# A change to a kernel

A Trainium2 kernel in raw Bass for eight cores. Each change is traced through the code before it is run; then its result is given, and at the end why.

## The inputs

From the reference program:

~~~python
D_MODEL = 1024
BATCH = 2
SEQ = 8192
DEPTH = 1
HEAD_DIM = 64
N_Q_HEADS = D_MODEL // HEAD_DIM
N_KV_HEADS = N_Q_HEADS // 8
GROUP = N_Q_HEADS // N_KV_HEADS
WINDOW = 128
BLOCK = 128
ATTN_WIDTH = N_Q_HEADS * HEAD_DIM
KV_WIDTH = N_KV_HEADS * HEAD_DIM
CONV_WIDTH = D_MODEL
CONV_K = 3
N_BRANCH = 2
D_FF = -(-8 * D_MODEL // (3 * 256)) * 256
IN_WIDTH = ATTN_WIDTH + 2 * KV_WIDTH + 3 * CONV_WIDTH + N_BRANCH * D_MODEL
N_MOD = 6
EPS = 1e-6
kernel_name = "hybrid_swa_sink_shortconv_gated_merge_adaln_block"
def setup_inputs(seed: int = 0) -> dict:
    key = jax.random.key(seed)
    ks = jax.random.split(key, 16)
    f32 = jnp.float32
    nrm = lambda k, shape, s: jax.random.normal(k, shape, f32) * s
    return {
        "x": nrm(ks[0], (BATCH, SEQ, D_MODEL), 1.0),
        "c": nrm(ks[1], (BATCH, D_MODEL), 1.0),
        "w_ada": nrm(ks[2], (DEPTH, D_MODEL, N_MOD * D_MODEL), D_MODEL ** -0.5),
        "b_ada": nrm(ks[3], (DEPTH, N_MOD * D_MODEL), 0.02),
        "g_mix": 1.0 + nrm(ks[4], (DEPTH, D_MODEL), 0.02),
        "w_in": nrm(ks[5], (DEPTH, D_MODEL, IN_WIDTH), D_MODEL ** -0.5),
        "b_in": nrm(ks[6], (DEPTH, IN_WIDTH), 0.02),
        "sinks": nrm(ks[7], (DEPTH, N_Q_HEADS), 0.5),
        "conv_w": nrm(ks[8], (DEPTH, CONV_K, CONV_WIDTH), CONV_K ** -0.5),
        "w_out": nrm(ks[9], (DEPTH, D_MODEL, D_MODEL), D_MODEL ** -0.5),
        "g_ffn": 1.0 + nrm(ks[10], (DEPTH, D_MODEL), 0.02),
        "w_ffn_in": nrm(ks[11], (DEPTH, D_MODEL, 2 * D_FF), D_MODEL ** -0.5),
        "w_ffn_out": nrm(ks[12], (DEPTH, D_FF, D_MODEL), D_FF ** -0.5),
        "g_final": 1.0 + nrm(ks[13], (D_MODEL,), 0.02),
    }
~~~

## The kernel

This version passes the check below. Parts that the changes do not touch are left out, as marked.

~~~python
import contextlib
import numpy as np
import concourse.bass as bass
import concourse.mybir as mybir
from concourse.bass_utils import run_bass_kernel_spmd
F32 = mybir.dt.float32
BF16 = mybir.dt.bfloat16
AF = mybir.ActivationFunctionType
ALU = mybir.AluOpType
AX = mybir.AxisListType
D = 1024
NT = 2048
NTH = NT + 128
DFF = 2816
NFC = 22
FGROUPS = [list(range(0, 8)), list(range(8, 15)), list(range(15, 22))]
NZ = 50
EPS = 1e-6
NCORES = 8
CW = 410
NCST = 163
class Op:
    __slots__ = ("eng", "fns", "deps", "cost", "prio", "dma", "nbytes", "idx", "sem", "value", "need",
                 "start", "end", "clock", "left", "users", "lat")
class Prog:
    ENGS = ("pe", "act", "dve", "pool", "sp")
    WINDOW = 0.25
    def __init__(self):
        self.ops = []
        self.segs = {}
        self.prio = 0.0
        self.sem_prev = {}
        self.last = {}
    def _touch(self, space, lo, hi):
        segs = self.segs.setdefault(space, [])
        out = []
# ... lines 37 to 75 left out
        return out
    def op(self, eng, fns, reads=(), writes=(), cost=0.3, dma=None, nbytes=0, prio=None, after=(), lat=0.0):
        o = Op()
        o.eng, o.cost, o.dma, o.nbytes, o.lat = eng, cost, dma, nbytes, lat
        o.fns = fns if isinstance(fns, list) else [fns]
        o.idx = len(self.ops)
        o.prio = self.prio if prio is None else prio
        o.deps = {}
        o.need = False
        for iv in reads:
            for s in self._touch(*iv):
                if s[2] is not None:
                    o.deps[s[2].idx] = "raw"
                s[3].append(o)
        for iv in writes:
            for s in self._touch(*iv):
                if s[2] is not None:
                    o.deps.setdefault(s[2].idx, "waw")
                for rd in s[3]:
                    if rd is not o:
                        o.deps.setdefault(rd.idx, "war")
                s[2] = o
                s[3] = []
        for p in after:
            o.deps.setdefault(p.idx, "raw")
        if dma is not None:
            if dma in self.sem_prev:
                o.deps[self.sem_prev[dma].idx] = "raw"
            self.sem_prev[dma] = o
        o.deps.pop(o.idx, None)
        self.last[eng] = o
        self.ops.append(o)
        return o
# ... lines 109 to 171 left out
    def link(self):
        ops = self.ops
        for o in ops:
            for d, kind in o.deps.items():
                p = ops[d]
                if p.dma is None and o.dma is None and p.eng == o.eng and (p.eng == "pe" or kind == "war"):
                    continue
                p.need = True
        cnt = {e: 0 for e in self.ENGS}
        dcnt = {}
        for e in self.ENGS:
            for o in self.order[e]:
                if o.dma is not None:
                    dcnt[o.dma] = dcnt.get(o.dma, 0) + 16
                    o.sem, o.value = o.dma, dcnt[o.dma]
                else:
                    if o.need:
                        cnt[e] += 1
                    o.sem, o.value = e, cnt[e]
        self.dma_cnt = dcnt
        known = {e: {} for e in self.ENGS}
        ptr = {e: 0 for e in self.ENGS}
        placed = set()
        waits = {}
        total = len(ops)
        while len(placed) < total:
            moved = False
            for e in self.ENGS:
                while ptr[e] < len(self.order[e]):
                    o = self.order[e][ptr[e]]
                    if any(d not in placed for d in o.deps):
                        break
                    k = known[e]
                    need = []
                    for d, kind in o.deps.items():
                        p = ops[d]
                        if p.dma is None and o.dma is None and p.eng == e and (e == "pe" or kind == "war"):
                            continue
                        need.append(p)
                    need.sort(key=lambda p: -p.end)
                    ws = {}
                    for p in need:
                        if k.get(p.sem, 0) >= p.value:
                            continue
                        ws[p.sem] = max(ws.get(p.sem, 0), p.value)
                        for s, v in p.clock.items():
                            if k.get(s, 0) < v:
                                k[s] = v
                        k[p.sem] = max(k.get(p.sem, 0), p.value)
                    waits[o.idx] = ws
                    o.clock = dict(k)
                    placed.add(o.idx)
                    ptr[e] += 1
                    moved = True
            if not moved:
                raise RuntimeError("the order cannot run")
        self.waits = waits
# ... lines 229 to 239 left out
class Buf:
    def __init__(self, nc, name, offset, n, dt):
        self.t = nc.alloc_sbuf_tensor_at(name, [128, n], dt, offset=offset)
        self.at, self.n = offset, n
        self.es = 4 if dt == F32 else 2
    def __getitem__(self, ab):
        a, b = ab
        return self.t[:, a:b]
    def iv(self, a=0, b=None):
        b = self.n if b is None else b
        return ("s", self.at + a * self.es, self.at + b * self.es)
def act_us(n, ptr=1):
    return 0.17 + 0.09 * ptr + n * 0.000833
def dve_us(n, rate=1.0, psum=False):
    return (0.21 if psum else 0.17) + n * 0.00104 / rate
def pool_us(n):
    return 0.15 + n * 0.0023
MM = 0.2158
def build_program():
    nc = bass.Bass("TRN2", target_bir_lowering=False)
    P = Prog()
    def din(name, shape):
        return nc.dram_tensor(name, list(shape), F32, kind="ExternalInput").ap()
# ... lines 263 to 272 left out
    mscr_d = nc.dram_tensor("mscr", [4, 4, 1024], F32, kind="Internal").ap()
    out_d = nc.dram_tensor("out", [4, 128, 4096], F32, kind="ExternalOutput").ap()
    base = 16512
    A_X = base
    A_H = A_X + 65536
    A_MG = A_H + 34816
    A_K = A_MG + 32768
    A_V = A_K + 4352
    A_WS = A_V + 4352
    A_AT = A_WS + 16384
    A_C = A_AT + 48384
    def buf(name, at, n, dt):
        return Buf(nc, name, at, n, dt)
    X = buf("xres", A_X, 16384, F32)
    H = buf("h", A_H, 8 * NTH, BF16)
    MG = buf("mg", A_MG, 16384, BF16)
    KT = buf("kT", A_K, NTH, BF16)
    VS = buf("vS", A_V, NTH, BF16)
    WS = buf("ws", A_WS, 8192, BF16)
    QT = buf("qT", A_AT, 2048, BF16)
    U = buf("u", A_AT + 4096, 2052, F32)
    CV = buf("cv", A_AT + 12320, 2048, F32)
    TA = buf("ta", A_AT + 20512, 2048, F32)
    CX = buf("cx", A_AT + 28704, 820, F32)
    TG = buf("tg", A_AT + 32000, 1024, F32)
    RD = buf("rden", A_AT + 36096, 512, F32)
    NR = buf("nrm", A_AT + 38144, 768, F32)
    PT = buf("pT", A_AT + 41216, 3072, BF16)
    VT = buf("vT", A_AT + 47360, 512, BF16)
    XH = buf("xh", A_AT, 1024, F32)
    XN0 = buf("xn0", A_AT + 12320, 4096, BF16)
    XNH = buf("xnH", A_AT + 20512, 1024, BF16)
    XN = buf("xn", A_MG + 4096, 4096, BF16)
    XN1 = buf("xn1", A_AT + 28704, 4096, BF16)
    WA = [buf("wadaA", A_MG, 8192, BF16), buf("wadaB", A_MG + 16384, 8192, BF16)]
    MROW = buf("mrow", A_X, 1024, F32)
    FS = buf("fws", A_AT + 12320, 8192, BF16)
    SQ = buf("sq", A_AT + 28704, 1536, F32)
    ACC = buf("acc", A_AT, 1024, F32)
    RS = buf("rs", A_AT + 4096, 2048, F32)
    SG = buf("sg", A_AT + 41216, 1536, BF16)
    FO = buf("fwo", A_WS, 8192, BF16)
# ... lines 315 to 317 left out
    places = {}
    for name, n, dt in (("cst", NCST, F32), ("mask", 896, BF16), ("onesf", 128, F32), ("onesb", 64, BF16),
                        ("scf", 8, F32), ("scb", 8, BF16), ("screp", 256, BF16), ("esink", 8, F32), ("hb", NZ, F32),
                        ("modc", 48, F32), ("a1", 8, F32), ("a2", 8, F32), ("ga1", 8, F32), ("eps", 1, F32),
                        ("mc4", 128, F32), ("ss", 20, F32), ("rstd", 20, F32), ("ident", 128, BF16)):
        places[name] = buf(name, at, n, dt)
        at += (n * (4 if dt == F32 else 2) + 31) // 32 * 32
    assert at <= 229344, at
    CST, MASK, ONESF, ONESB = places["cst"], places["mask"], places["onesf"], places["onesb"]
    SCF, SCB, SCREP, ESINK, HB = places["scf"], places["scb"], places["screp"], places["esink"], places["hb"]
    MODC, A1, A2, GA1, EPSC, MC4 = places["modc"], places["a1"], places["a2"], places["ga1"], places["eps"], places["mc4"]
    SS, RSTD, IDENT = places["ss"], places["rstd"], places["ident"]
    O_C, O_BADA, O_GMIX, O_GFFN, O_GFIN, O_BIN, O_SINK, O_CONV, O_FLAG = 0, 8, 56, 64, 72, 80, 130, 138, 162
    def cst(o, n=1):
        return CST[o, o + n]
    cst_iv = CST.iv()
    es = contextlib.ExitStack()
    with es:
        psum = es.enter_context(nc.psum_tensor("psum", [128, 4096], F32))
        def bank(b, n=1):
            return psum[:, b * 512:(b + n) * 512]
        def pv_(b, n=1):
            return ("p", b, b + n)
        banks = [0, 1, 2, 3]
        rot = [0]
        def nb():
            rot[0] += 1
            return banks[rot[0] % len(banks)]
        def h_iv(col, n):
            return [H.iv(k * NTH + col, k * NTH + col + n) for k in range(8)]
        def hk(k, col, n):
            return H[k * NTH + col, k * NTH + col + n]
        h3 = H.t[:].rearrange("p (k t) -> p k t", k=8)
        P.prio = 0
        P.op("sp", lambda e: e.dma_start(out=CST.t[:], in_=cst_d), writes=[cst_iv], dma="d_cst", cost=0.1, nbytes=83000)
        P.op("pool", lambda e: e.dma_start(out=IDENT.t[:], in_=msk_d[:, 896:1024]), writes=[IDENT.iv()], dma="d_id", cost=0.6, nbytes=65536)
        def load_x(tt, src, after=(), only=None):
            last = None
            for q in range(2) if only is None else (only,):
                a = tt * 4096 + q * 2048
                last = P.op("sp", lambda e, a=a, q=q: e.dma_start(out=X[a, a + 2048], in_=src[tt, :, q * 2048:(q + 1) * 2048]),
                     writes=[X.iv(a, a + 2048)], dma=f"d_x{tt}{q}", cost=0.1, nbytes=1048576, after=after)
            return last
        load_x(0, xtok_d)
        P.op("sp", lambda e: e.dma_start(out=XH.t[:], in_=xhalo_d), writes=[XH.iv()], dma="d_xh", cost=0.1, nbytes=524288)
        load_x(1, xtok_d)
        def load_wada(v, st, parts=4, after=(), only=None):
            w = 8192 // parts
            out = []
            for q in range(parts) if only is None else (only,):
                out.append(P.op("pool", lambda e, q=q: e.dma_start(out=st[q * w, (q + 1) * w], in_=wada_d[v, :, q * w:(q + 1) * w]),
                                writes=[st.iv(q * w, (q + 1) * w)], dma=f"d_wa{st.at}_{q}", cost=0.7, nbytes=4194304 // parts, after=after))
            return out
        load_wada(1, WA[0])
# ... lines 372 to 375 left out
        for co in range(8):
            zsrc[NZ + co] = (wout_d, co)
        zloaded = set()
        def load_z(zi, after=()):
            if zi in zloaded or zi not in zsrc:
                return
            zloaded.add(zi)
            src, i = zsrc[zi]
            s = zi % 8
            P.op("pool", lambda e: e.dma_start(out=WS[s * 1024, (s + 1) * 1024], in_=src[i]),
                 writes=[WS.iv(s * 1024, (s + 1) * 1024)], dma=f"d_ws{s}", cost=0.6, nbytes=524288, after=after)
        for zi in range(8):
            load_z(zi)
        P.op("pool", lambda e: e.dma_start(out=MASK.t[:], in_=msk_d[:, 0:896]), writes=[MASK.iv()], dma="d_msk", cost=0.6, nbytes=458752)
        x2 = load_x(2, xtok_d, after=(P.sem_prev["d_ws4"],))
        load_x(3, xtok_d, after=(x2,))
        P.op("dve", lambda e: e.memset(EPSC.t[:], EPS), writes=[EPSC.iv()], cost=0.1)
        P.op("dve", lambda e: e.memset(ONESF.t[:], 1.0), writes=[ONESF.iv()], cost=0.2)
        P.op("dve", lambda e: e.memset(ONESB.t[:], 1.0), writes=[ONESB.iv()], cost=0.2)
        P.op("act", lambda e: e.activation(out=SCF.t[:], in_=cst(O_C, 8), func=AF.Silu), reads=[cst_iv], writes=[SCF.iv()], cost=1.5)
        P.op("dve", lambda e: e.tensor_copy(out=SCB.t[:], in_=SCF.t[:]), reads=[SCF.iv()], writes=[SCB.iv()], cost=0.17)
        P.op("dve", lambda e: e.tensor_copy(out=SCREP.t[:].rearrange("p (k n) -> p k n", k=8),
                                            in_=SCF.t[:].rearrange("p (k o) -> p k o", o=1).to_broadcast([128, 8, 32])),
             reads=[SCF.iv()], writes=[SCREP.iv()], cost=0.5)
        P.op("dve", lambda e: e.tensor_scalar(out=HB.t[:], in0=cst(O_BIN, NZ), scalar1=0.5, scalar2=None, op0=ALU.mult),
             reads=[cst_iv], writes=[HB.iv()], cost=0.2)
        P.op("act", lambda e: e.activation(out=ESINK.t[:], in_=cst(O_SINK, 8), func=AF.Exp), reads=[cst_iv], writes=[ESINK.iv()], cost=1.5)
        def rstd_of(total, n, sd, slack, b, in_psum):
            P.op("pe", [lambda e: e.matmul(bank(b)[:, 0:n], lhsT=ONESF.t[:], rhs=total[0][total[1], total[1] + n], start=True, stop=True)],
                 reads=[ONESF.iv(), total[0].iv(total[1], total[1] + n)], writes=[pv_(b)], cost=4 * n / 2400 + 0.2, lat=slack)
            d, o = sd
            P.op("act", lambda e: e.activation(out=d[o, o + n], in_=bank(b)[:, 0:n], func=AF.Sqrt, bias=EPSC.t[:], scale=1.0 / D),
                 reads=[pv_(b), EPSC.iv()], writes=[d.iv(o, o + n)], cost=act_us(n))
            P.op("dve", lambda e: e.reciprocal(out=bank(b)[:, 0:n] if in_psum else d[o + n, o + 2 * n], in_=d[o, o + n]),
                 reads=[d.iv(o, o + n)], writes=[pv_(b)] if in_psum else [d.iv(o + n, o + 2 * n)], cost=0.1 + n * 0.0066)
        def stats(src, a, nblk, s0, out, engs=("act",)):
            for i in range(nblk):
                if engs[i % len(engs)] == "dve":
                    P.op("dve", lambda e, i=i: e.scalar_tensor_tensor(out=out[i * 1024, (i + 1) * 1024], in0=src[a + i * 1024, a + (i + 1) * 1024],
                                                                      scalar=1.0, in1=src[a + i * 1024, a + (i + 1) * 1024], op0=ALU.mult,
                                                                      op1=ALU.mult, accum_out=SS[s0 + i, s0 + i + 1]),
                         reads=[src.iv(a + i * 1024, a + (i + 1) * 1024)],
                         writes=[out.iv(i * 1024, (i + 1) * 1024), SS.iv(s0 + i, s0 + i + 1)], cost=1.3)
                    continue
                P.op("act", lambda e, i=i: e.activation(out=out[i * 1024, (i + 1) * 1024], in_=src[a + i * 1024, a + (i + 1) * 1024],
                                                        func=AF.Square, accum_out=SS[s0 + i, s0 + i + 1]),
                     reads=[src.iv(a + i * 1024, a + (i + 1) * 1024)], writes=[out.iv(i * 1024, (i + 1) * 1024), SS.iv(s0 + i, s0 + i + 1)],
                     cost=1.24)
        def roots(s0, n):
            P.op("act", lambda e: e.activation(out=RSTD[s0, s0 + n], in_=SS[s0, s0 + n], func=AF.Sqrt, bias=EPSC.t[:], scale=1.0 / D),
                 reads=[SS.iv(s0, s0 + n), EPSC.iv()], writes=[RSTD.iv(s0, s0 + n)], cost=1.6)
            P.op("dve", lambda e: e.reciprocal(out=RSTD[s0, s0 + n], in_=RSTD[s0, s0 + n]),
                 reads=[RSTD.iv(s0, s0 + n)], writes=[RSTD.iv(s0, s0 + n)], cost=0.16)
        def scale(src, a, nblk, s0, out, engs):
            for i in range(nblk):
                io = dict(reads=[src.iv(a + i * 1024, a + (i + 1) * 1024), RSTD.iv(s0 + i, s0 + i + 1)],
                          writes=[out.iv(i * 1024, (i + 1) * 1024)])
                if engs[i] == "act":
                    P.op("act", lambda e, i=i: e.activation(out=out[i * 1024, (i + 1) * 1024], in_=src[a + i * 1024, a + (i + 1) * 1024],
                                                            func=AF.Copy, scale=RSTD[s0 + i, s0 + i + 1]), cost=1.15, **io)
                else:
                    P.op("dve", lambda e, i=i: e.tensor_scalar(out=out[i * 1024, (i + 1) * 1024], in0=src[a + i * 1024, a + (i + 1) * 1024],
                                                               scalar1=RSTD[s0 + i, s0 + i + 1], scalar2=None, op0=ALU.mult), cost=0.75, **io)
        def turn(xn, nblk, hcol, bks, engs, only=None):
            n = nblk * 128
            per = 1024 // n
            for g in range(8 // per) if only is None else only:
                b = bks[g] if bks else nb()
                tp = bank(b).bitcast(BF16)
                P.op("pe", [lambda e, j=j, i=i, g=g, tp=tp: e.transpose(tp[:, j * n + i * 128:j * n + (i + 1) * 128],
                                                                 xn[i * 1024 + (g * per + j) * 128, i * 1024 + (g * per + j + 1) * 128],
                                                                 IDENT.t[:]) for j in range(per) for i in range(nblk)],
                     reads=[xn.iv(), IDENT.iv()], writes=[pv_(b)], cost=0.105 * per * nblk)
                for j in range(per):
                    k = g * per + j
                    io = dict(reads=[pv_(b), A1.iv(), MODC.iv(0, 8)], writes=[H.iv(k * NTH + hcol, k * NTH + hcol + n)])
                    src = tp[:, j * n:(j + 1) * n]
                    if engs[g % len(engs)] == "act":
                        P.op("act", lambda e, k=k, src=src: e.activation(out=hk(k, hcol, n), in_=src, func=AF.Identity,
                                                                         bias=MODC[k, k + 1], scale=A1[k, k + 1]), cost=act_us(n), **io)
                    else:
                        P.op("dve", lambda e, k=k, src=src: e.tensor_scalar(out=hk(k, hcol, n), in0=src, scalar1=A1[k, k + 1],
                                                                            scalar2=MODC[k, k + 1], op0=ALU.mult, op1=ALU.add),
                             cost=0.1 + n * 0.00073, **io)
        def prep(tt):
            xn = XN if tt == 2 else XN1
            stats(X, tt * 4096, 4, 1 + 4 * tt, xn, ("act", "act", "act", "dve"))
            roots(1 + 4 * tt, 4)
            scale(X, tt * 4096, 4, 1 + 4 * tt, xn, ("dve", "act", "dve", "dve"))
        def turned(tt):
            turn(XN if tt == 2 else XN1, 4, 128 + 512 * tt, None, ("dve", "act") if tt == 2 else ("dve",))
        stats(X, 0, 4, 1, XN0)
        stats(XH, 0, 1, 0, XNH)
        roots(0, 5)
        scale(X, 0, 4, 1, XN0, ("dve", "act", "dve", "dve"))
        scale(XH, 0, 1, 0, XNH, ("act",))
        stats(X, 4096, 4, 5, XN1, ("act", "dve"))
        roots(5, 4)
        scale(X, 4096, 4, 5, XN1, ("dve", "act", "dve", "act"))
        def mods_cols(v, st, half):
            b = 2
            for k in range(8):
                P.op("pe", [lambda e, k=k, j=j: e.matmul(bank(b)[:, j:j + 1], lhsT=st[k * 1024 + j * 128, k * 1024 + (j + 1) * 128],
                                                         rhs=SCB[k, k + 1], start=(k == 0 and j == 0), stop=(k == 7 and j == 7),
                                                         skip_group_check=True) for j in range(8)],
                     reads=[st.iv(k * 1024, (k + 1) * 1024), SCB.iv()], writes=[pv_(b)], cost=0.8)
            P.op("dve", lambda e: e.tensor_tensor(out=MODC[v * 8, v * 8 + 8], in0=bank(b)[:, 0:8], in1=cst(O_BADA + 8 * v, 8), op=ALU.add),
                 reads=[pv_(b), cst_iv], writes=[MODC.iv(v * 8, v * 8 + 8)], cost=0.2)
        mods_cols(1, WA[0], 0)
        P.op("dve", lambda e: e.scalar_tensor_tensor(out=A1.t[:], in0=MODC[8, 16], scalar=1.0, in1=cst(O_GMIX, 8), op0=ALU.add, op1=ALU.mult),
             reads=[MODC.iv(8, 16), cst_iv], writes=[A1.iv()], cost=0.2)
        mods_cols(0, WA[1], 0)
        turn(XN0, 4, 128, (4, 5, 6, 7), ("dve", "act"))
# ... lines 489 to 495 left out
        def used(zi):
            uses[zi] -= 1
            if uses[zi] == 0:
                load_z(zi + 8)
        def group(zi, col, n):
            s = zi % 8
            b = nb()
            P.op("pe", [lambda e, k=k: e.matmul(bank(b)[:, 0:n], lhsT=WS[s * 1024 + k * 128, s * 1024 + (k + 1) * 128],
                                                rhs=hk(k, col, n), start=(k == 0), stop=(k == 7)) for k in range(8)],
                 reads=[WS.iv(s * 1024, (s + 1) * 1024)] + h_iv(col, n), writes=[pv_(b)], cost=8 * max(n / 2400 + 0.0025, 0.1))
            used(zi)
            return b
        def bias(zi):
            return cst(O_BIN + zi)
        def k_tile(col, n):
            b = group(0, col, n)
            P.op("act", lambda e: e.activation(out=KT[col, col + n], in_=bank(b)[:, 0:n], func=AF.Identity, bias=bias(0)),
                 reads=[pv_(b), cst_iv], writes=[KT.iv(col, col + n)], cost=act_us(n))
# ... lines 514 to 525 left out
        def k_v(tt):
            k_tile(128 + 512 * tt, 512)
            v_tile(128 + 512 * tt, 512)
        def ZB(c, which):
            return 2 + 6 * c + which
        Q_, GA_, CX_, CC_, CB_, GC_ = range(6)
        marks = []
        def q_tile(c, t):
            b = group(ZB(c, Q_), 128 + 512 * t, 512)
            marks.append(P.op("act", lambda e: e.activation(out=QT[512 * t, 512 * t + 512], in_=bank(b), func=AF.Identity, bias=bias(ZB(c, Q_))),
                 reads=[pv_(b), cst_iv], writes=[QT.iv(512 * t, 512 * t + 512)], cost=act_us(512)))
        def ga_tile(c, t):
            b = group(ZB(c, GA_), 128 + 512 * t, 512)
            z = ZB(c, GA_)
            P.op("act", lambda e: e.activation(out=TA[512 * t, 512 * t + 512], in_=bank(b), func=AF.Tanh, scale=0.5, bias=HB[z, z + 1]),
                 reads=[pv_(b), HB.iv()], writes=[TA.iv(512 * t, 512 * t + 512)], cost=act_us(512))
        cxn = [0]
        def cx_tile(c, j):
            b = group(ZB(c, CX_), 126 + CW * j, CW)
            o = (cxn[0] % 2) * CW
            P.op("act", lambda e: e.activation(out=CX[o, o + CW], in_=bank(b)[:, 0:CW], func=AF.Identity, bias=bias(ZB(c, CX_))),
                 reads=[pv_(b), cst_iv], writes=[CX.iv(o, o + CW)], cost=act_us(CW))
# ... lines 548 to 557 left out
        def taps(c, t):
            a = 512 * t
            P.op("act", lambda e: e.activation(out=CV[a, a + 512], in_=U[a, a + 512], func=AF.Copy, scale=cst(O_CONV + c)),
                 reads=[U.iv(a, a + 512), cst_iv], writes=[CV.iv(a, a + 512)], cost=act_us(512))
            for tap in (1, 2):
                P.op("dve", lambda e, tap=tap: e.scalar_tensor_tensor(out=CV[a, a + 512], in0=U[a + tap, a + tap + 512],
                                                                      scalar=cst(O_CONV + 8 * tap + c), in1=CV[a, a + 512],
                                                                      op0=ALU.mult, op1=ALU.add),
                     reads=[U.iv(a + tap, a + tap + 512), CV.iv(a, a + 512), cst_iv], writes=[CV.iv(a, a + 512)], cost=dve_us(512))
        def cb_tile(c, t):
            a = 512 * t
            b = group(ZB(c, CB_), 128 + a, 512)
            P.op("dve", lambda e: e.scalar_tensor_tensor(out=CV[a, a + 512], in0=bank(b), scalar=bias(ZB(c, CB_)), in1=CV[a, a + 512],
                                                         op0=ALU.add, op1=ALU.mult),
                 reads=[pv_(b), cst_iv, CV.iv(a, a + 512)], writes=[CV.iv(a, a + 512)], cost=dve_us(512, 1, True))
# ... lines 573 to 586 left out
        def conv_ready(t):
            conv_done.add(t)
            for c, i in [p for p in pending if p[1] // 2 == t]:
                pending.remove((c, i))
                merge(c, i)
        sc2 = psum[:, 4 * 512:6 * 512].rearrange("p (h q) -> p h q", h=2)
        ptn = [0]
        def kbs(s):
            return [kb for kb in (2 * s - 1, 2 * s) if kb <= 15]
# ... lines 596 to 621 left out
        def pv(c, s, o):
            def part(kb, bk, c0, w, p0, start):
                out = []
                for den in (0, 256):
# ... lines 626 to 632 left out
            def ivs(kb):
                return [VS.iv((kb + 1) * 128, (kb + 2) * 128), ONESB.iv(), PT.iv(o, o + 1024)]
# ... lines 635 to 659 left out
        def merge(c, i):
            a = 256 * i
            no = (i % 3) * 256
            m0 = c * 2048 + a
            P.op("pool", lambda e: e.tensor_tensor(out=MG[m0, m0 + 256], in0=NR[no, no + 256], in1=CV[a, a + 256], op=ALU.add),
                 reads=[NR.iv(no, no + 256), CV.iv(a, a + 256)], writes=[MG.iv(m0, m0 + 256)], cost=pool_us(256))
        def mods_rows(slot, v):
# ... lines 667 to 683 left out
            P.op("dve", lambda e: e.tensor_reduce(out=MODC[v * 8, v * 8 + 8], in_=MC4[mo, mo + 32].rearrange("p (q j) -> p j q", q=4),
                                                  axis=AX.X, op=ALU.add),
                 reads=[MC4.iv(mo, mo + 32)], writes=[MODC.iv(v * 8, v * 8 + 8)], cost=0.2, lat=25.0)
            P.op("dve", lambda e: e.tensor_tensor(out=MODC[v * 8, v * 8 + 8], in0=MODC[v * 8, v * 8 + 8], in1=cst(O_BADA + 8 * v, 8), op=ALU.add),
                 reads=[MODC.iv(v * 8, v * 8 + 8), cst_iv], writes=[MODC.iv(v * 8, v * 8 + 8)], cost=0.2)
            if v == 4:
                P.op("dve", lambda e: e.scalar_tensor_tensor(out=A2.t[:], in0=MODC[32, 40], scalar=1.0, in1=cst(O_GFFN, 8),
                                                             op0=ALU.add, op1=ALU.mult),
                     reads=[MODC.iv(32, 40), cst_iv], writes=[A2.iv()], cost=0.2)
            if v == 2:
                P.op("dve", lambda e: e.tensor_scalar(out=GA1.t[:], in0=MODC[16, 24], scalar1=0.5, scalar2=None, op0=ALU.mult),
                     reads=[MODC.iv(16, 24)], writes=[GA1.iv()], cost=0.2)
        pos = [100.0]
        def step_pos(n=1):
            pos[0] += n
            P.prio = pos[0]
        def conv_seq(c, with_first):
            seq = []
            for t in range(4):
                for j in ([0, 1] if t == 0 else [t + 1]):
                    seq.append(lambda j=j: cx_tile(c, j))
                    seq.append(lambda j=j: cc_tile(c, j))
                seq.append(lambda t=t: (taps(c, t), cb_tile(c, t)))
                seq.append(lambda t=t: (gc_tile(c, t), conv_ready(t)))
            return seq
        def attn(c, s):
            o = scores(c, s)
            pv(c, s, o)
        for c in range(8):
            conv_done.clear()
            if c == 0:
                order_t = [[lambda t=t: k_v(t), lambda t=t: q_tile(0, t), lambda t=t: ga_tile(0, t)] for t in range(4)]
                conv = conv_seq(0, True)
                cut = [0, 6, 10, 14, 18]
                seq = []
# ... lines 719 to 734 left out
            else:
                seq = [lambda t=t: q_tile(c, t) for t in range(4)] + [lambda t=t: ga_tile(c, t) for t in range(4)] + conv_seq(c, False)
            n = len(seq)
            first = n - 18
            steps = 0
            for i, f in enumerate(seq):
# ... lines 741 to 743 left out
                if c in (1, 2, 3):
                    m, r = divmod(at - 1, 19)
                    if 0 <= m < 4 and r % 3 == 0 and r < 12:
                        load_wada((3, 4, 2, 5)[m], WA[1], 4, after=(P.last["act"],), only=r // 3)
                    if 0 <= m < 4 and r == 15:
                        mods_rows(m, (3, 4, 2, 5)[m])
                if c in (4, 5) and i % 6 == 2 and i < 24:
                    load_x((c - 4) * 2 + i // 12, xt_d, after=(P.last["act"],), only=i // 6 % 2)
                if i >= first and steps < 9 and (i - first) % 2 == 1:
                    attn(c, steps)
                    steps += 1
            while steps < 9:
                attn(c, steps)
                steps += 1
            assert not pending
        def xi(tt, co, lo=0, n=512):
            a = (tt * 8 + co) * 512 + lo
            return a, a + n
        sqn = [0]
        def square_add(tt, co, lo, n, acc, addeng):
            a0, a1 = xi(tt, co, lo, n)
            if co == 0:
                P.op("act", lambda e: e.activation(out=ACC[acc, acc + n], in_=X[a0, a1], func=AF.Square),
                     reads=[X.iv(a0, a1)], writes=[ACC.iv(acc, acc + n)], cost=act_us(n, 0))
                return
            o = (sqn[0] % 3) * 512
            sqn[0] += 1
            P.op("act", lambda e: e.activation(out=SQ[o, o + n], in_=X[a0, a1], func=AF.Square),
                 reads=[X.iv(a0, a1)], writes=[SQ.iv(o, o + n)], cost=act_us(n, 0))
            P.op(addeng, lambda e: e.tensor_tensor(out=ACC[acc, acc + n], in0=ACC[acc, acc + n], in1=SQ[o, o + n], op=ALU.add),
                 reads=[ACC.iv(acc, acc + n), SQ.iv(o, o + n)], writes=[ACC.iv(acc, acc + n)],
                 cost=pool_us(n) if addeng == "pool" else dve_us(n))
        def w_out(tt, co):
            zi = NZ + co
            s = zi % 8
            b = nb()
            P.op("pe", [lambda e, c=c: e.matmul(bank(b), lhsT=WS[s * 1024 + c * 128, s * 1024 + (c + 1) * 128],
                                                rhs=MG[c * 2048 + tt * 512, c * 2048 + (tt + 1) * 512], start=(c == 0), stop=(c == 7))
                        for c in range(8)],
                 reads=[WS.iv(s * 1024, (s + 1) * 1024)] + [MG.iv(c * 2048 + tt * 512, c * 2048 + (tt + 1) * 512) for c in range(8)],
                 writes=[pv_(b)], cost=8 * MM)
            a0, a1 = xi(tt, co)
            P.op("dve", lambda e: e.scalar_tensor_tensor(out=X[a0, a1], in0=bank(b), scalar=GA1[co, co + 1], in1=X[a0, a1],
                                                         op0=ALU.mult, op1=ALU.add),
                 reads=[pv_(b), GA1.iv(), X.iv(a0, a1)], writes=[X.iv(a0, a1)], cost=dve_us(512, 1, True))
            square_add(tt, co, 0, 512, (tt % 2) * 512, "pool")
        def second_norm(tt):
            ro = (tt % 2) * 1024
            sb = 6 + tt % 2
            rstd_of((ACC, (tt % 2) * 512), 512, (RS, ro), 1.5, sb, True)
            P.prio = pos[0] + (16 if tt in (1, 2) else 9)
            for k in range(8):
                a = tt * 4096 + k * 512
                P.op("dve", lambda e, a=a, k=k: e.tensor_tensor(out=hk(k, 128 + 512 * tt, 512), in0=X[a, a + 512], in1=bank(sb), op=ALU.mult),
                     reads=[X.iv(a, a + 512), pv_(sb)], writes=[H.iv(k * NTH + 128 + 512 * tt, k * NTH + 640 + 512 * tt)],
                     cost=dve_us(512, 1, True))
            for k in range(8):
                iv = H.iv(k * NTH + 128 + 512 * tt, k * NTH + 640 + 512 * tt)
                P.op("act", lambda e, k=k: e.activation(out=hk(k, 128 + 512 * tt, 512), in_=hk(k, 128 + 512 * tt, 512), func=AF.Identity,
                                                        bias=MODC[24 + k, 25 + k], scale=A2[k, k + 1]),
                     reads=[iv, A2.iv(), MODC.iv(24, 32)], writes=[iv], cost=act_us(512))
        floaded = set()
        sgn = [0]
        def fslot(zi):
            if zi < LASTZ + 8:
                return FS, zi % 8 * 1024
            i = zi - LASTZ - 8
            return (F2, i * 1024) if i < 4 else (F3, (i - 4) * 1024)
        LASTZ = 2 * FGROUPS[2][0]
        def load_f(zi):
            if zi in floaded or zi >= 2 * NFC:
                return
            floaded.add(zi)
            w, o = fslot(zi)
            P.op("pool", lambda e: e.dma_start(out=w[o, o + 1024], in_=wfi_d[zi]),
                 writes=[w.iv(o, o + 1024)], dma=f"d_f{w.at}_{o}", cost=0.6, nbytes=524288)
        def load_fo(jl, j):
            P.op("pool", lambda e: e.dma_start(out=FO[jl * 1024, (jl + 1) * 1024], in_=wfo_d[j]),
                 writes=[FO.iv(jl * 1024, (jl + 1) * 1024)], dma=f"d_fo{jl}", cost=0.6, nbytes=524288)
        def ff_in(j, jl, tt):
            bs = []
            for z in (2 * j, 2 * j + 1):
                w, wo = fslot(z)
                b = nb()
                bs.append(b)
                P.op("pe", [lambda e, k=k, w=w, wo=wo, b=b: e.matmul(bank(b), lhsT=w[wo + k * 128, wo + (k + 1) * 128],
                                                                     rhs=hk(k, 128 + tt * 512, 512), start=(k == 0), stop=(k == 7)) for k in range(8)],
                     reads=[w.iv(wo, wo + 1024)] + h_iv(128 + tt * 512, 512), writes=[pv_(b)], cost=8 * MM)
            o = (sgn[0] % 3) * 512
            sgn[0] += 1
            P.op("act", lambda e: e.activation(out=SG[o, o + 512], in_=bank(bs[0]), func=AF.Silu),
                 reads=[pv_(bs[0])], writes=[SG.iv(o, o + 512)], cost=act_us(512, 0))
            m0 = jl * 2048 + tt * 512
            P.op("dve", lambda e: e.tensor_tensor(out=MG[m0, m0 + 512], in0=bank(bs[1]), in1=SG[o, o + 512], op=ALU.mult),
                 reads=[pv_(bs[1]), SG.iv(o, o + 512)], writes=[MG.iv(m0, m0 + 512)], cost=dve_us(512, 1, True))
        def ff_out(nj, tt, co, lo, n):
            b = nb()
            P.op("pe", [lambda e, jl=jl: e.matmul(bank(b)[:, 0:n], lhsT=FO[jl * 1024 + co * 128, jl * 1024 + (co + 1) * 128],
                                                  rhs=MG[jl * 2048 + tt * 512 + lo, jl * 2048 + tt * 512 + lo + n],
                                                  start=(jl == 0), stop=(jl == nj - 1)) for jl in range(nj)],
                 reads=[FO.iv(jl * 1024 + co * 128, jl * 1024 + (co + 1) * 128) for jl in range(nj)]
                 + [MG.iv(jl * 2048 + tt * 512 + lo, jl * 2048 + tt * 512 + lo + n) for jl in range(nj)],
                 writes=[pv_(b)], cost=nj * max(n / 2400 + 0.0025, 0.1))
            a0, a1 = xi(tt, co, lo, n)
            P.op("dve", lambda e: e.scalar_tensor_tensor(out=X[a0, a1], in0=bank(b)[:, 0:n], scalar=MODC[40 + co, 41 + co], in1=X[a0, a1],
                                                         op0=ALU.mult, op1=ALU.add),
                 reads=[pv_(b), MODC.iv(40, 48), X.iv(a0, a1)], writes=[X.iv(a0, a1)], cost=dve_us(n, 1, True))
        outs = []
        def finish_tile(tt, lo, n, i, on_dve=()):
            ro = (i % 2) * 1024
            P.prio = pos[0] + (5 if n == 512 else 0)
            sb = 6 + i % 2
            on_bank = len(on_dve) == 8 or n == 512
            rstd_of((ACC, (i % 2) * 512), n, (RS, ro), 1.5 if n == 512 else 0.0, sb, on_bank)
            P.prio = pos[0] + (14 if n == 512 else 1)
            for co in range(8):
                a0, a1 = xi(tt, co, lo, n)
                rs = bank(sb)[:, 0:n] if on_bank else RS[ro + n, ro + 2 * n]
                io = dict(reads=[X.iv(a0, a1), pv_(sb) if on_bank else RS.iv(ro + n, ro + 2 * n), cst_iv], writes=[X.iv(a0, a1)])
                if n == 512 or co in on_dve:
                    P.op("dve", lambda e, co=co, a0=a0, a1=a1: e.scalar_tensor_tensor(
                            out=X[a0, a1], in0=X[a0, a1], scalar=cst(O_GFIN + co), in1=rs, op0=ALU.mult, op1=ALU.mult), cost=dve_us(n), **io)
                else:
                    P.op("act", lambda e, co=co, a0=a0, a1=a1: e.activation(out=X[a0, a1], in_=X[a0, a1], func=AF.Copy, scale=cst(O_GFIN + co)),
                         reads=[X.iv(a0, a1), cst_iv], writes=[X.iv(a0, a1)], cost=act_us(n), prio=P.prio - 8)
                    P.op("pool", lambda e, a0=a0, a1=a1: e.tensor_tensor(out=X[a0, a1], in0=X[a0, a1], in1=rs, op=ALU.mult),
                         cost=pool_us(n), **io)
                if co % 2 == 1:
                    s = f"d_o{co // 2 + (4 if lo else 0)}"
                    src = X[tt * 4096 + (co - 1) * 512, tt * 4096 + (co + 1) * 512].rearrange("p (k t) -> p k t", k=2)[:, :, lo:lo + n]
                    dst = out_d[tt, :, (co - 1) * 512:(co + 1) * 512].rearrange("p (k t) -> p k t", k=2)[:, :, lo:lo + n]
                    P.op("sp", lambda e, src=src, dst=dst: e.dma_start(out=dst, in_=src),
                         reads=[X.iv(*xi(tt, co - 1, lo, n)), X.iv(*xi(tt, co, lo, n))], writes=[("o", tt * 100 + co * 10 + lo // 256, tt * 100 + co * 10 + lo // 256 + 1)],
                         dma=s, cost=0.1, nbytes=n * 1024)
        banks[:] = [0, 1, 2, 3, 4, 5]
        rot[0] = -1
        for z in range(8):
            load_f(z)
        for what, tt in (("w", 0), ("w", 1), ("w", 2), ("f", 0), ("w", 3), ("f", 1), ("f", 2), ("f", 3)):
# ... lines 883 to 887 left out
            else:
                for j in range(4):
                    step_pos(2)
                    ff_in(j, j, tt)
        for G, js in enumerate(FGROUPS):
            last = G == len(FGROUPS) - 1
            nj = len(js)
            if last:
                for j in js:
                    load_f(2 * j)
                    load_f(2 * j + 1)
            else:
                for j in js[4 if G == 0 else 0:]:
                    load_f(2 * j)
                    load_f(2 * j + 1)
                    for tt in range(4):
                        step_pos(2)
                        ff_in(j, js.index(j), tt)
            for jl, j in enumerate(js):
                load_fo(jl, j)
            def out_of(i, tt, lo, n, cos, end):
                for co in cos:
                    step_pos()
                    ff_out(nj, tt, co, lo, n)
                    if last:
                        square_add(tt, co, lo, n, (i % 2) * 512, "pool" if not end or co in (1, 2) else "dve")
                if last and n == 512:
                    finish_tile(tt, lo, n, i)
            def in_of(tt, part):
                for j in part:
                    step_pos(2)
                    ff_in(j, js.index(j), tt)
            every = list(range(8))
            if not last:
                for tt in range(4):
                    out_of(tt, tt, 0, 512, every, False)
                continue
            in_of(0, js)
            for tt in range(1, 4):
                in_of(tt, js[:1])
                out_of(tt - 1, tt - 1, 0, 512, every, False)
                in_of(tt, js[1:])
            out_of(3, 3, 0, 256, every, False)
            out_of(4, 3, 256, 256, every, True)
            finish_tile(3, 0, 256, 3, (6, 7))
            finish_tile(3, 256, 256, 4, every)
        P.schedule()
        P.link()
        sems = {}
        for s in list(Prog.ENGS) + sorted(P.dma_cnt):
            sems[s] = es.enter_context(nc.semaphore("s_" + s))
        block = es.enter_context(nc.Block())
        @block.tensor
        def _(eng):
            P.replay("pe", eng, sems)
        @block.scalar
        def _(eng):
            P.replay("act", eng, sems)
        @block.vector
        def _(eng):
            P.replay("dve", eng, sems)
        @block.gpsimd
        def _(eng):
            P.replay("pool", eng, sems)
        @block.sync
        def _(eng):
            P.replay("sp", eng, sems)
            for i in range(8):
                eng.wait_ge(sems[f"d_o{i}"], P.dma_cnt[f"d_o{i}"])
    return nc, P
def _col(vec, nchunks):
    return np.asarray(vec, np.float32).reshape(nchunks, 128).T
def prepare_inputs(x, c, w_ada, b_ada, g_mix, w_in, b_in, sinks, conv_w, w_out, g_ffn, w_ffn_in, w_ffn_out, g_final):
# ... lines 961 to 1000 left out
    for i in range(NCORES):
# ... lines 1002 to 1007 left out
        xhalo = np.zeros((128, 1024), f32)
        if not first:
            xhalo = np.ascontiguousarray(x[b, s - 128:s])
        flag = np.full((128, 1), 0.0 if first else 1.0, f32)
        cst = np.concatenate([_col(c[b], 8), _col(b_ada, 48), _col(g_mix, 8), _col(g_ffn, 8), _col(g_final, 8), b_in[cols].T,
                              sink_col, convw_col, flag], axis=1)
        msk = np.concatenate([cur, prev, cur, prev, zero if first else prev, cur, prev, eye], axis=1)
        in_maps.append(dict(xt=xt, xtok=xtok, xhalo=xhalo, cst=np.ascontiguousarray(cst.astype(f32)), msk=np.ascontiguousarray(msk),
                            w_ada_l=w_ada_l, w_in_l=w_in_l, w_out_l=w_out_l, w_fi_l=w_fi_l, w_fo_l=w_fo_l))
    return in_maps
_CACHE = {}
# ... lines 1019 to 1030 left out
~~~

## The check

Each version is built for the chip and then run in the instruction-level simulator with its race detector on. The run must end, and the outputs must be finite and agree with the reference within bounds. A version can fail by a data race, a semaphore race, a deadlock, NaN or inf, wrong values, a read of memory that it has not written, or a refusal by the build. The simulator fills memory that was never written with NaN and refuses most reads of bytes that still belong to an earlier tile.

## Change 1, to the kernel above

~~~diff
--- before.py
+++ after.py
@@ -400,14 +400,25 @@
         P.op("dve", lambda e: e.tensor_scalar(out=HB.t[:], in0=cst(O_BIN, NZ), scalar1=0.5, scalar2=None, op0=ALU.mult),
              reads=[cst_iv], writes=[HB.iv()], cost=0.2)
         P.op("act", lambda e: e.activation(out=ESINK.t[:], in_=cst(O_SINK, 8), func=AF.Exp), reads=[cst_iv], writes=[ESINK.iv()], cost=1.5)
-        def rstd_of(total, n, sd, slack, b, in_psum):
-            P.op("pe", [lambda e: e.matmul(bank(b)[:, 0:n], lhsT=ONESF.t[:], rhs=total[0][total[1], total[1] + n], start=True, stop=True)],
-                 reads=[ONESF.iv(), total[0].iv(total[1], total[1] + n)], writes=[pv_(b)], cost=4 * n / 2400 + 0.2, lat=slack)
+        def rstd_of(srcs, n, sd, slack, b):
+            nk = n // 128
             d, o = sd
-            P.op("act", lambda e: e.activation(out=d[o, o + n], in_=bank(b)[:, 0:n], func=AF.Sqrt, bias=EPSC.t[:], scale=1.0 / D),
-                 reads=[pv_(b), EPSC.iv()], writes=[d.iv(o, o + n)], cost=act_us(n))
-            P.op("dve", lambda e: e.reciprocal(out=bank(b)[:, 0:n] if in_psum else d[o + n, o + 2 * n], in_=d[o, o + n]),
-                 reads=[d.iv(o, o + n)], writes=[pv_(b)] if in_psum else [d.iv(o + n, o + 2 * n)], cost=0.1 + n * 0.0066)
+            last = len(srcs) - 1
+            P.op("pe", [lambda e, m=m, i=i: e.matmul(bank(b)[:, i:i + 1], lhsT=srcs[m][0][srcs[m][1] + i * 128, srcs[m][1] + (i + 1) * 128],
+                                                     rhs=ONESF.t[:, 0:1], start=(m == 0 and i == 0), stop=(m == last and i == nk - 1),
+                                                     skip_group_check=True) for m in range(last + 1) for i in range(nk)],
+                 reads=[ONESF.iv()] + [t.iv(a, a + n) for t, a in srcs], writes=[pv_(b)], cost=0.25 * nk * (last + 1), lat=slack)
+            P.op("act", lambda e: e.activation(out=d[o, o + nk], in_=bank(b)[:, 0:nk], func=AF.Sqrt, bias=EPSC.t[:], scale=1.0 / D),
+                 reads=[pv_(b), EPSC.iv()], writes=[d.iv(o, o + nk)], cost=0.3)
+            P.op("dve", lambda e: e.reciprocal(out=d[o + 8, o + 8 + nk], in_=d[o, o + nk]),
+                 reads=[d.iv(o, o + nk)], writes=[d.iv(o + 8, o + 8 + nk)], cost=0.16)
+            P.op("dve", lambda e: e.tensor_tensor(out=d[o + 512, o + 512 + n].rearrange("p (i t) -> p i t", i=nk),
+                                                  in0=IDENT.t[:].rearrange("p (o t) -> p o t", o=1).to_broadcast([128, nk, 128]),
+                                                  in1=d[o + 8, o + 8 + nk].rearrange("p (i o) -> p i o", o=1).to_broadcast([128, nk, 128]),
+                                                  op=ALU.mult),
+                 reads=[IDENT.iv(), d.iv(o + 8, o + 8 + nk)], writes=[d.iv(o + 512, o + 512 + n)], cost=0.1 + n / 900)
+            P.op("pe", [lambda e: e.matmul(bank(b)[:, 0:n], lhsT=ONESF.t[:], rhs=d[o + 512, o + 512 + n], start=True, stop=True)],
+                 reads=[ONESF.iv(), d.iv(o + 512, o + 512 + n)], writes=[pv_(b)], cost=4 * n / 2400 + 0.1)
         def stats(src, a, nblk, s0, out, engs=("act",)):
             for i in range(nblk):
                 if engs[i % len(engs)] == "dve":
@@ -770,6 +781,8 @@
             sqn[0] += 1
             P.op("act", lambda e: e.activation(out=SQ[o, o + n], in_=X[a0, a1], func=AF.Square),
                  reads=[X.iv(a0, a1)], writes=[SQ.iv(o, o + n)], cost=act_us(n, 0))
+            if addeng is None:
+                return (SQ, o)
             P.op(addeng, lambda e: e.tensor_tensor(out=ACC[acc, acc + n], in0=ACC[acc, acc + n], in1=SQ[o, o + n], op=ALU.add),
                  reads=[ACC.iv(acc, acc + n), SQ.iv(o, o + n)], writes=[ACC.iv(acc, acc + n)],
                  cost=pool_us(n) if addeng == "pool" else dve_us(n))
@@ -790,7 +803,7 @@
         def second_norm(tt):
             ro = (tt % 2) * 1024
             sb = 6 + tt % 2
-            rstd_of((ACC, (tt % 2) * 512), 512, (RS, ro), 1.5, sb, True)
+            rstd_of([(ACC, (tt % 2) * 512)], 512, (RS, ro), 1.5, sb)
             P.prio = pos[0] + (16 if tt in (1, 2) else 9)
             for k in range(8):
                 a = tt * 4096 + k * 512
@@ -820,7 +833,7 @@
         def load_fo(jl, j):
             P.op("pool", lambda e: e.dma_start(out=FO[jl * 1024, (jl + 1) * 1024], in_=wfo_d[j]),
                  writes=[FO.iv(jl * 1024, (jl + 1) * 1024)], dma=f"d_fo{jl}", cost=0.6, nbytes=524288)
-        def ff_in(j, jl, tt):
+        def ff_in(j, jl, tt, cuts=(0, 512)):
             bs = []
             for z in (2 * j, 2 * j + 1):
                 w, wo = fslot(z)
@@ -831,11 +844,14 @@
                      reads=[w.iv(wo, wo + 1024)] + h_iv(128 + tt * 512, 512), writes=[pv_(b)], cost=8 * MM)
             o = (sgn[0] % 3) * 512
             sgn[0] += 1
-            P.op("act", lambda e: e.activation(out=SG[o, o + 512], in_=bank(bs[0]), func=AF.Silu),
-                 reads=[pv_(bs[0])], writes=[SG.iv(o, o + 512)], cost=act_us(512, 0))
-            m0 = jl * 2048 + tt * 512
-            P.op("dve", lambda e: e.tensor_tensor(out=MG[m0, m0 + 512], in0=bank(bs[1]), in1=SG[o, o + 512], op=ALU.mult),
-                 reads=[pv_(bs[1]), SG.iv(o, o + 512)], writes=[MG.iv(m0, m0 + 512)], cost=dve_us(512, 1, True))
+            for c0, c1 in zip(cuts, cuts[1:]):
+                n = c1 - c0
+                m0 = jl * 2048 + tt * 512 + c0
+                P.op("act", lambda e, c0=c0, c1=c1: e.activation(out=SG[o + c0, o + c1], in_=bank(bs[0])[:, c0:c1], func=AF.Silu),
+                     reads=[pv_(bs[0])], writes=[SG.iv(o + c0, o + c1)], cost=act_us(n, 0))
+                P.op("dve", lambda e, c0=c0, c1=c1, m0=m0, n=n: e.tensor_tensor(out=MG[m0, m0 + n], in0=bank(bs[1])[:, c0:c1], in1=SG[o + c0, o + c1],
+                                                                               op=ALU.mult),
+                     reads=[pv_(bs[1]), SG.iv(o + c0, o + c1)], writes=[MG.iv(m0, m0 + n)], cost=dve_us(n, 1, True))
         def ff_out(nj, tt, co, lo, n):
             b = nb()
             P.op("pe", [lambda e, jl=jl: e.matmul(bank(b)[:, 0:n], lhsT=FO[jl * 1024 + co * 128, jl * 1024 + (co + 1) * 128],
@@ -849,25 +865,27 @@
                                                          op0=ALU.mult, op1=ALU.add),
                  reads=[pv_(b), MODC.iv(40, 48), X.iv(a0, a1)], writes=[X.iv(a0, a1)], cost=dve_us(n, 1, True))
         outs = []
-        def finish_tile(tt, lo, n, i, on_dve=()):
+        def finish_tile(tt, lo, n, i, on_dve=(), more=()):
             ro = (i % 2) * 1024
             P.prio = pos[0] + (5 if n == 512 else 0)
             sb = 6 + i % 2
-            on_bank = len(on_dve) == 8 or n == 512
-            rstd_of((ACC, (i % 2) * 512), n, (RS, ro), 1.5 if n == 512 else 0.0, sb, on_bank)
+            rstd_of([(ACC, (i % 2) * 512)] + list(more), n, (RS, ro), 1.5 if n == 512 else 0.0, sb)
+            if n < 512 and len(on_dve) < 8:
+                P.op("act", lambda e: e.activation(out=RS[ro + 768, ro + 768 + n], in_=bank(sb)[:, 0:n], func=AF.Copy),
+                     reads=[pv_(sb)], writes=[RS.iv(ro + 768, ro + 768 + n)], cost=act_us(n))
             P.prio = pos[0] + (14 if n == 512 else 1)
             for co in range(8):
                 a0, a1 = xi(tt, co, lo, n)
-                rs = bank(sb)[:, 0:n] if on_bank else RS[ro + n, ro + 2 * n]
-                io = dict(reads=[X.iv(a0, a1), pv_(sb) if on_bank else RS.iv(ro + n, ro + 2 * n), cst_iv], writes=[X.iv(a0, a1)])
+                rs = bank(sb)[:, 0:n]
+                io = dict(reads=[X.iv(a0, a1), pv_(sb), cst_iv], writes=[X.iv(a0, a1)])
                 if n == 512 or co in on_dve:
                     P.op("dve", lambda e, co=co, a0=a0, a1=a1: e.scalar_tensor_tensor(
-                            out=X[a0, a1], in0=X[a0, a1], scalar=cst(O_GFIN + co), in1=rs, op0=ALU.mult, op1=ALU.mult), cost=dve_us(n), **io)
+                            out=X[a0, a1], in0=X[a0, a1], scalar=cst(O_GFIN + co), in1=rs, op0=ALU.mult, op1=ALU.mult), cost=dve_us(n, 1, True), **io)
                 else:
                     P.op("act", lambda e, co=co, a0=a0, a1=a1: e.activation(out=X[a0, a1], in_=X[a0, a1], func=AF.Copy, scale=cst(O_GFIN + co)),
                          reads=[X.iv(a0, a1), cst_iv], writes=[X.iv(a0, a1)], cost=act_us(n), prio=P.prio - 8)
-                    P.op("pool", lambda e, a0=a0, a1=a1: e.tensor_tensor(out=X[a0, a1], in0=X[a0, a1], in1=rs, op=ALU.mult),
-                         cost=pool_us(n), **io)
+                    P.op("pool", lambda e, a0=a0, a1=a1: e.tensor_tensor(out=X[a0, a1], in0=X[a0, a1], in1=RS[ro + 768, ro + 768 + n], op=ALU.mult),
+                         reads=[X.iv(a0, a1), RS.iv(ro + 768, ro + 768 + n)], writes=[X.iv(a0, a1)], cost=pool_us(n))
                 if co % 2 == 1:
                     s = f"d_o{co // 2 + (4 if lo else 0)}"
                     src = X[tt * 4096 + (co - 1) * 512, tt * 4096 + (co + 1) * 512].rearrange("p (k t) -> p k t", k=2)[:, :, lo:lo + n]
@@ -905,32 +923,38 @@
                         ff_in(j, js.index(j), tt)
             for jl, j in enumerate(js):
                 load_fo(jl, j)
-            def out_of(i, tt, lo, n, cos, end):
+            def out_of(i, tt, lo, n, cos, ends=("pool",) * 8):
+                more = []
                 for co in cos:
                     step_pos()
                     ff_out(nj, tt, co, lo, n)
                     if last:
-                        square_add(tt, co, lo, n, (i % 2) * 512, "pool" if not end or co in (1, 2) else "dve")
+                        r = square_add(tt, co, lo, n, (i % 2) * 512, ends[co])
+                        if r:
+                            more.append(r)
                 if last and n == 512:
                     finish_tile(tt, lo, n, i)
+                return more
             def in_of(tt, part):
                 for j in part:
                     step_pos(2)
-                    ff_in(j, js.index(j), tt)
+                    ff_in(j, js.index(j), tt, (0, 256, 512) if tt == 3 and j == js[-1] else (0, 512))
             every = list(range(8))
             if not last:
                 for tt in range(4):
-                    out_of(tt, tt, 0, 512, every, False)
+                    out_of(tt, tt, 0, 512, every)
                 continue
             in_of(0, js)
             for tt in range(1, 4):
                 in_of(tt, js[:1])
-                out_of(tt - 1, tt - 1, 0, 512, every, False)
+                out_of(tt - 1, tt - 1, 0, 512, every)
                 in_of(tt, js[1:])
-            out_of(3, 3, 0, 256, every, False)
-            out_of(4, 3, 256, 256, every, True)
+            P.op("act", lambda e: e.activation(out=RS[512, 513], in_=EPSC.t[:], func=AF.Sqrt), reads=[EPSC.iv()], writes=[RS.iv(512, 513)],
+                 cost=1.5, after=(P.last["act"],))
+            out_of(3, 3, 0, 256, every, ("pool",) * 6 + ("dve",) * 2)
+            more = out_of(4, 3, 256, 256, every, ("pool",) * 5 + ("dve", None, None))
             finish_tile(3, 0, 256, 3, (6, 7))
-            finish_tile(3, 256, 256, 4, every)
+            finish_tile(3, 256, 256, 4, every, more)
         P.schedule()
         P.link()
         sems = {}
~~~

### Trace

1. The hunks, in order.
 - `rstd_of` now takes a list of sources. It touches PSUM bank `b` columns 0..nk-1 and then 0..n-1, `RS` at o, o+8 and o+512, plus `IDENT` and `ONESF`. The `in_psum` argument is gone.
 - `square_add` returns `(SQ, o)` when `addeng` is None.
 - `second_norm` calls the new form.
 - `ff_in` gets `cuts`, which split the Silu and the multiply by columns of `SG`, `MG` and two banks.
 - `finish_tile` gets `more`, an ACT copy of bank `sb` into `RS[ro+768..]`, and readers moved onto bank or copy.
 - `out_of` and `in_of` get `ends`, `more` and `cuts`. A one-column Sqrt into `RS[512,513]` is added before the tail.

2. First matmuls of `rstd_of`, n=512, nk=4, one source. lhsT is a [128,128] fp32 block, rhs is `ONESF.t[:, 0:1]`, and the output is `bank(b)[:, i:i+1]`. Row p of column i is the sum over partitions of the squares of token 128i+p, which is the wanted total. `start` is true only at m=0, i=0. Does clearing the whole bank's bits hurt columns 1..3? The Trainium skill's PSUM page says a matmul without the first flag overwrites where the bit is clear and adds where it is set. Column 1 is therefore overwritten at m=0. With three sources (m=0,1,2, nk=2), m=1 finds its bit set by m=0 and adds. The loop has m outside and i inside, and no other start falls between. The values are right.

3. Root and reciprocal. ACT writes `d[o, o + nk]` and DVE writes `d[o + 8, o + 8 + nk]`. nk is at most 4, so 0..3 and 8..11 are disjoint. Both are declared, and the DVE read of the ACT output is a raw dep.

4. Diagonal. `IDENT` viewed as [128,1,128] is broadcast to nk, and the reciprocals as [128,nk,1] are broadcast to 128. Element (p,i,t) is eye[p,t]·r[p,i]. `eye` is the last 128 columns of `msk`, loaded from `msk_d[:, 896:1024]` at the start. Ones-transpose times this gives r[t,i] at column 128i+t on every partition: the per-token rstd broadcast that the norm needs. Both inputs start at partition 0, and a bf16 operand beside an fp32 one already occurs with `SG` in `ff_in`. Off-diagonal products are 0 times a finite number, because EPS keeps the root above zero. DVE reads its own reciprocal through a raw dep, and `link` skips same-engine deps only for pe or war, so a wait is placed.

5. Extents. `RS` has 2048 elements. For ro=1024 the diagonal ends at 1024+512+512=2048. For n=256 it covers ro+512..ro+768 and the ACT copy covers ro+768..ro+1024, disjoint and in bounds. In bytes, `RS` runs A_AT+4096 to A_AT+12288, below `FS` at A_AT+12320 and above `ACC`, which ends at A_AT+4096. The allocations of F2 and F3 are in lines left out; `RS` keeps its declared size.

6. The second PE write into bank `b`. Can it overwrite the totals before ACT reads them? Sqrt registered a read of `pv_(b)`, and the final matmul writes `pv_(b)`, which gives a war dep from pe to act. The engines differ, so `link` keeps it. The matmul also waits for the DVE diagonal. The first matmul of a later tile in bank 6 or 7 has war deps on all readers registered since the last write. `nb()` hands out only 0..5 in this phase, so ordinary groups stay off 6 and 7.

7. `ff_in` with cuts (0,256,512), used at tt=3, j=21 only. First trip: ACT reads `bank(bs[0])[:, 0:256]` into SG[o..o+256], and DVE reads `bank(bs[1])` into MG at m0=6*2048+1536=13824. Second trip: the same at +256, m0=14080. Do ACT and DVE share a bank here? No: bs[0] and bs[1] come from two consecutive `nb()` calls. Defaults bind c0, c1, m0 and n. Both half reads join the reader list, so the next PE write to either bank waits for both. `ff_out` with lo=0 needs only the first half; its MG interval names exactly that half.

8. `ends`. 6+2=8 entries, and 5+1+2=8 entries. In `out_of(4, ...)`, co=0 takes the early return, 1..4 add on pool, 5 adds on dve, and 6 and 7 return SQ slots. Consecutive `sqn` values give different slots of the three. No later `square_add` exists to reuse them, and the rstd matmul lists them in `reads`. ACC plus two SQ blocks makes all eight squares. `finish_tile(3, 0, 256, 3, (6, 7))` comes between, and it touches ACC 512 and RS 1024 up only.

9. The table-warming Sqrt writes `RS[512,513]`. Could it damage the diagonal of tile 2 (i=2, ro=0, 512..1023)? `finish_tile(2)` was emitted earlier and its final matmul read that interval, so a war dep on pe holds the write. Tile i=4 rewrites the column later, with a waw dep. EPSC is written at the start. The `after` names an existing earlier op, so no cycle is formed. Which position `schedule` gives it is in code left out.

10. `finish_tile` for i=3, n=256, sb=7. ACT copies `bank(sb)[:, 0:n]` to RS[1792..2047]. Pool multiplies X by that SBUF copy for co 0..5, which is legal since pool touches no PSUM, and it has a raw dep on the ACT copy. DVE handles co 6 and 7 with `in1=rs`, which is now bank 7. What orders the ACT read of bank 7 against those two DVE reads? `op` appends readers and adds deps only for raw, waw and war. Both sides depend on the same final matmul, and no printed dep joins them. Before the change these DVE ops read `RS`, so this pairing is new.

11. Weight of step 10. The Trainium skill's PSUM page warns that ACT and DVE reading one bank and quadrant at once raise a collision on silicon, reads against reads included, so this is a real hardware hazard. No byte is altered by two reads, and the page does not say whether the check's detector counts a read pair. Whether the reads coincide also rests on the unseen `schedule`. The other tiles are clean: n=512 has only DVE reading the finished bank, and i=4 has all eight co on DVE and no copy. In `second_norm` only DVE reads it.

12. The remaining `finish_tile` accesses. For co 0..5 ACT scales X in place and pool then reads it, a raw dep. The output DMA reads both co intervals after their last writers. `scalar_tensor_tensor` has one PSUM tensor input only, which is legal. The closure `rs` is bound per call to one `sb`, so late evaluation gives the same bank.

13. Weighing. The algebra, extents, written-bits, dependencies and engine rules close. The riskiest new access is the unordered ACT and DVE read pair on bank 7. It is hazardous on the chip, yet it would fail this check only if the detector treats two reads as a bank conflict. Every read-write pair on that bank is closed by `writes=[pv_(b)]` against the registered readers. The forecast is a pass, with a bank conflict as the main alternative.

Verdict before the run: it passes the check (chance of passing: 70 in 100).

### Result

The version failed with a data race.

~~~text
PsumBankConflict: PSUM bank conflict (core 0): DVE READ(psum) and the earlier Activation READ(psum) both use PSUM bank 7, partitions 0-31, and nothing orders them: the earlier instruction is Activation instruction #569 and engine DVE is only synchronized with Activation instructions through #568.
Prior Instruction I-7558 : ACT Activation out=[dt.float32@rs_70_set+1792:[[2048, 128], [1, 256]]] in=[dt.float32@psum_set+3584:[[4096, 128], [1, 256]], 0, 1, 0] func=ActivationFunctionType.Copy  update:S[s_act]++1
Current Instruction I-9275 : DVE TensorScalarPtr out=[dt.float32@xres_43_set+15360:[[16384, 128], [1, 256]]] in=[dt.float32@xres_43_set+15360:[[16384, 128], [1, 256]], dt.float32@cst_75_set+78:[[163, 128], [1, 1]], dt.float32@psum_set+3584:[[4096, 128], [1, 256]]] op0=AluOpType.mult reverse0=False op1=AluOpType.mult reverse1=False apply_transpose=False is_tensor_scalar_addr=False is_scalar_tensor_tensor=True is_tensor_tensor_scan=False negate_second_output=False  update:S[s_dve]++1
~~~

## Trying a fix

Step 10 found this pair. Activation #569 is the ACT copy at `RS` 1792; the current DVE instruction is co 6 (`X` 15360 = 30*512, `cst` 78 = 72+6), reading `psum` 3584 = 7*512. In the mixed tile, DVE should read the copy, which brings a raw dep.

~~~diff
--- before.py
+++ after.py
@@ -877,6 +877,7 @@
             for co in range(8):
                 a0, a1 = xi(tt, co, lo, n)
-                rs = bank(sb)[:, 0:n]
-                io = dict(reads=[X.iv(a0, a1), pv_(sb), cst_iv], writes=[X.iv(a0, a1)])
+                on_bank = n == 512 or len(on_dve) == 8
+                rs = bank(sb)[:, 0:n] if on_bank else RS[ro + 768, ro + 768 + n]
+                io = dict(reads=[X.iv(a0, a1), pv_(sb) if on_bank else RS.iv(ro + 768, ro + 768 + n), cst_iv], writes=[X.iv(a0, a1)])
                 if n == 512 or co in on_dve:
                     P.op("dve", lambda e, co=co, a0=a0, a1=a1: e.scalar_tensor_tensor(
~~~

DVE no longer touches bank 7 in the mixed tile: co 6 and 7 read `RS` 1792..2047, and the declared interval makes them wait for the ACT copy. Pool only reads the same copy. The n=512 tiles and tile 4 have no ACT copy, so their bank reads stay on DVE. No space is added. The remaining risk is a fault later in the run, in tile 4 or in the values, that the stop hid. Chance of passing: 90 in 100.

The patched version passed the check.

The run confirms that the race is gone and nothing behind it fails the check; the patched version was not run on a chip. The patch cures the fault: in the mixed tile only ACT reads the bank. It gives up the direct bank read of co 6 and 7 and their freedom to start before the ACT copy ends. Their modelled cost stays `dve_us(n, 1, True)`, the PSUM figure. No other printed tile needs the repair.

## Why change 1 failed

The Trainium skill's PSUM page decides the case: two engines on one PSUM bank and quadrant must be kept apart, two reads included. It reports ScalarE reads against VectorE reads raising `PSUM_COLLISION`, with colliding readers mostly getting wrong data, so the fault is real on a chip when the two reads overlap; that overlap was not run.

Before the change, with `on_bank` false, DVE and pool read `RS[ro + n, ro + 2 * n]` in SBUF, and only ACT's Sqrt read the bank.

The trace in hindsight. Step 10 found the exact pair and that nothing printed joins it. Steps 11 and 13 went wrong: "it would fail this check only if the detector treats two reads as a bank conflict" was treated as open and then settled towards a pass. The check lists data races, and reads against reads collide, so an unordered pair was the finding. Step 13 also said that the "dependencies" close, which this pair contradicts: nothing orders its two reads.

Step 11 also said "Whether the reads coincide also rests on the unseen `schedule`"; the detector asks for an order, not for coincidence. No later wait was shown to supply one: both reads depend on the final matmul, which precedes the ACT copy.

Step 6's "`nb()` hands out only 0..5 in this phase" is right. Step 7's "two consecutive `nb()` calls" is right too.

To carry over. When a change gives one bank and quadrant of PSUM a second reading engine, look for an order between the two reads, direct or through a chain of dependencies. A tracker that links readers only to writers supplies none unless a write comes between the reads or a chain of dependencies joins them, and a shared producer does not order them.
